# A change to a kernel

A Trainium2 kernel in raw Bass. Each change is traced through the code before it is run; then its result is given, and at the end why.

## The inputs

From the reference program:

~~~python
D_MODEL = 1024
BATCH = 1
SEQ = 256
DEPTH = 1
GRID_W = 64
CTX_LEN = 256
MIX_W = D_MODEL
F_GROUPS = 4
F_DIM = D_MODEL // 8
FOURIER_W = F_GROUPS * F_DIM
GDN_HEADS = 4
GDN_DK = D_MODEL // 8
GDN_DV = D_MODEL // 8
QK_W = GDN_HEADS * GDN_DK
V_W = GDN_HEADS * GDN_DV
IN_W = FOURIER_W + 2 * QK_W + 2 * V_W + 4 * GDN_HEADS
SHORT_CONV = 3
CHUNK = 64
D_FF = ((8 * D_MODEL // 3 + 127) // 128) * 128
EPS = 1e-6
DEPTH_2 = 2
N_MIXERS = 2
N_LAYERS_A = (DEPTH_2 + 1) // 2
N_LAYERS_B = DEPTH_2 // 2
PLE_DIM = 256
CONV_A_WIDTH = 3
D_RNN = D_MODEL
LRU_BLOCK = 256
N_LRU_BLOCKS = D_RNN // LRU_BLOCK
CONV_B_WIDTH = 4
RG_C = 8.0
N_GROUPS = 4
EXPERTS_PER_GROUP = 8
N_EXPERTS = N_GROUPS * EXPERTS_PER_GROUP
TOP_K = 2
D_EXPERT = 512
ROUTE_BLOCK = 128
_drawn_inputs = setup_inputs
def setup_inputs(seed=0):
    out = dict(first_inputs(seed))
    for name, value in second_inputs(seed + 1).items():
        if name != "x":
            out[name + "_2"] = value
    return out
def setup_inputs(seed=0):
    import zlib
    import numpy as np
    out = dict(_drawn_inputs(seed))
    spreads = {}
    factors = {'b_rgate_b_2': 59.177,
     'b_igate_b_2': 31.412,
     'b_router_group_2': 5.198,
     'b_router_expert_2': 4.119,
     'norm_ple_2': 3.757,
     'b_ple_gate_2': 31.043}
    for name, (base, spread) in spreads.items():
        noise = np.random.default_rng([zlib.crc32(name.encode()), seed]).standard_normal(out[name].shape)
        drawn = base * np.exp(spread * noise) if base else spread * noise
        out[name] = __import__('jax').numpy.asarray(drawn.astype(out[name].dtype))
    for name, factor in factors.items():
        out[name] = (out[name] * factor).astype(out[name].dtype)
    return out
~~~

## The kernel

This version passes the check below. Parts that the changes do not touch are left out, as marked.

~~~python
import math
import numpy as np
import concourse.bass as bass
from concourse import mybir
F32 = mybir.dt.float32
F32R = mybir.dt.float32r
I32 = mybir.dt.int32
U32 = mybir.dt.uint32
ALU = mybir.AluOpType
ACT = mybir.ActivationFunctionType
AX = mybir.AxisListType.X
P = 128
D = 1024
KT = D // P
SEQ = 256
# ... lines 16 to 22 left out
RG_C = 8.0
# ... lines 24 to 33 left out
EXPERT_SLOTS = 10
EXPERT_RINGS = (0, 1, None, None, None, None, 2, 4, 3, 5)
CHUNK = 4096
NEG = -1e30
# ... lines 38 to 43 stand in the diff
    for name, n in items:
        out[name] = (at, n)
        at += n
    return out, at
PARAMS, PARAMS_N = layout([
# ... lines 49 to 51 left out
    ("lam", 16), ("norm_ffn", 16), ("norm_ple", 16), ("b_ple", 16), ("norm_final", 8),
    ("w_router", 2 * KT * 36), ("b_router", 2 * 36),
])
CONSTS, CONSTS_N = layout([
    ("ident", P), ("upper", P), ("lower", P), ("strict", P), ("ones", P), ("sel", P), ("iota", SLOTS), ("iota1", SLOTS), ("eps", 1),
# ... lines 57 to 59 left out
DENSE = [("ada0", 4, CHUNK), ("w_in", 5, CHUNK), ("fourier", 1, FOURIER_N), ("ada1", 4, CHUNK), ("ada2", 4, CHUNK), ("w_out", 2, CHUNK), ("w_up", 11, CHUNK),
         ("w_down", 8, FT * P), ("w_in_a", 6, CHUNK), ("w_out_a", 2, CHUNK), ("moe0", 0, 0), ("ple0", 2, CHUNK),
         ("w_in_b", 2, CHUNK), ("gates", 2, CHUNK), ("w_in_y", 2, CHUNK), ("w_out_b", 2, CHUNK), ("moe1", 0, 0),
         ("ple1", 2, CHUNK)]
N_DENSE = sum(count for _, count, _ in DENSE)
SPLIT = ("w_in", "w_out", "w_up", "w_down", "w_in_a", "w_out_a", "ple0", "w_in_b", "w_in_y", "ple1")
# ... lines 66 to 72 stand in the diff
def expert_loads(place):
    return len(range(place, EXPERT_CHUNKS, EXPERT_SLOTS))
def place_of(q):
# ... lines 76 to 87 left out
def plan():
    first, n, use, at = {}, 0, {}, 0
    for name, count, _ in DENSE:
        first[name] = n
        n += RING if name.startswith("moe") else count
    for name, count in USES:
        use[name] = at
        at += count
    free = {}
    for part in range(3):
        for c in range(4):
            free[first[f"ada{part}"] + c] = ("dense_full", ada_use(use, part, max(0, 2 * c - 1)) + 1)
    for c, last in enumerate((4, 8, 10, 12, 14)):
        free[first["w_in"] + c] = ("dense_full", use["kv"] + last)
# ... lines 102 to 112 left out
    for layer in range(2):
# ... lines 114 to 125 left out
    for name, count, _ in DENSE:
# ... lines 127 to 156 left out
        for half in range(2):
# ... lines 158 to 163 left out
FIRST, USE, FREE, SLOT, ARRIVAL, LOAD_AFTER, SPLITS, HIGH_SLOT, HIGH_AFTER, LOW_DONE, HALVED = plan()
# ... lines 165 to 171 left out
SEMAPHORES = [
# ... lines 173 to 185 left out
    "ple_w_load", "half_full", "ple_mm", "ple_sb", "emb_ready", "lru_log", "lru_r", "lru_exp", "lru_var", "lru_sqrt", "fin_ready",
# ... lines 187 to 189 left out
def build(nc, t):
    S = {name: nc.alloc_semaphore(name) for name in SEMAPHORES}
    rounded = {}
    def both_ways(name, shape):
        tensor = nc.alloc_sbuf_tensor(name, shape, F32)
# ... lines 195 to 200 left out
    bank = [nc.alloc_psum_tensor(f"bank{b}", [P, 512], F32) for b in range(8)]
    hT = nc.alloc_sbuf_tensor("hT", [P, KT, SEQ], F32)
    xn = both_ways("xn", [P, KT, 2, SEQ])
    params = both_ways("params", [P, PARAMS_N])
    consts = nc.alloc_sbuf_tensor("consts", [P, CONSTS_N], F32)
    work = both_ways("work", [P, WORK_N])
    mod = nc.alloc_sbuf_tensor("mod", [P, 48, 2], F32)
    gains = nc.alloc_sbuf_tensor("gains", [P, 5, KT], F32)
    spare = both_ways("spare", [P, CHUNK])
    flag = nc.alloc_sbuf_tensor("flag", [P, 1], I32)
    def par(name, a=0, size=None):
        at, n = PARAMS[name]
        return params[:, at + a:at + (n if size is None else a + size)]
    def con(name):
        at, n = CONSTS[name]
        return consts[:, at:at + n]
    def wk(name, size=None, off=0):
        at, n = WORK[name]
        return work[:, at + off:at + off + (size or n)]
    def flat(at, n):
        assert at + n <= WORK_N
        return work[:, at:at + n]
    ident, ones, strict = con("ident"), con("ones"), con("strict")
# ... lines 224 to 274 left out
    yT = flat(0, 2048).rearrange("p (k t) -> p k t", k=KT)
# ... lines 276 to 299 left out
    rstd_sb = flat(19552, SEQ)
    def rt(at, n):
        return flat(6728 + at, NH * n).rearrange("p (u c) -> p u c", u=NH)
    gsb = flat(2048, 2048).rearrange("p (k t) -> p k t", k=KT)
# ... lines 304 to 309 stand in the diff
        return pT[:, layer] if b == 1 else sq1[:, 2 * b:2 * b + 2]
    weighted, weighted_high, h_sq = (flat(at, 2048).rearrange("p (k t) -> p k t", k=KT) for at in (17504, 0, 4096))
    in_a_high, rstd_sq = flat(6144, 2048).rearrange("p (k t) -> p k t", k=KT), bank[5][:, 0:SEQ]
    high_store = [r[:] for r in ring]
    uu = yg = flat(2048, 2048).rearrange("p (k t) -> p k t", k=KT)
    rr = [flat(4096 + 2048 * d, 2048).rearrange("p (k t) -> p k t", k=KT) for d in range(2)]
    th, gi = ([flat(8192 + 1024 * (2 * i + d), 6144).rearrange("p (f k t) -> p f k t", f=6, k=4)[:, 0:5:4] for d in range(2)]
              for i in range(2))
    def row_of(x, j):
        return x[:, j // 4, j % 4]
    a_sq = [xnT, sq1]
    nls = flat(17408, 16)
    nlt = [flat(17424 + 16 * i, 16) for i in range(5)]
    xh2 = wk("dtmp").rearrange("p (k s t) -> p k s t", k=KT, s=2)
    cath = wk("ktok").rearrange("p (k t) -> p k t", k=KT)
    prodh = flat(10240, FT * SEQ).rearrange("p (f t) -> p f t", f=FT)
    yh = flat(4096, 2048).rearrange("p (k t) -> p k t", k=KT)
    xh = sq1
# ... lines 328 to 331 left out
    expert_slots = [([ring[r][:]], f"slot_full{r}") if r is not None else others[p] for p, r in enumerate(EXPERT_RINGS)]
    def transfers(q):
        return TOGETHER if q >= EXPERT_CHUNKS - 2 else len(expert_slots[q % EXPERT_SLOTS][0])
    def expert_arrived(eng, layer, q):
# ... lines 336 to 339 left out
        else:
            before = ARRIVAL[FIRST[f"moe{layer}"] + r] // 16 - 1
# ... lines 342 to 346 left out
    def arrived(eng, n, half=1):
# ... lines 348 to 352 left out
    def parts_of(n):
        size = FT * P if FIRST["w_down"] <= n < FIRST["w_down"] + 8 else CHUNK
# ... lines 355 to 360 left out
    def _(sp):
        def load(n, src, size):
            if LOAD_AFTER[n]:
                sem, value = LOAD_AFTER[n]
                sp.wait_ge(S[sem], value)
            sp.dma_start(ring[SLOT[n]][:, 0:size], src).then_inc(S[f"slot_full{SLOT[n]}"], 16)
        sp.dma_start(ctxT, t["ctx"]).then_inc(S["token_load"], 16)
        sp.dma_start(hT[:], t["x"]).then_inc(S["token_load"], 16)
        seen = 0
        for name, count, size in DENSE:
            base = FIRST[name]
            if not name.startswith("moe"):
                if name == "w_out_b":
                    up = t["w_up"][1].rearrange("e (p j) f -> e p (j f)", j=KT)
                    sp.wait_ge(S["dense_full"], USE["in_b"] + 2)
# ... lines 376 to 382 left out
            gate, up = (t[w][layer].rearrange("e (p j) f -> e p (j f)", j=KT) for w in ("w_gate", "w_up"))
            down = t["w_down"][layer].rearrange("e (p j) f -> e p (j f)", j=4)
            weights = (gate, up, down)
            def expert(q, only=None):
# ... lines 387 to 395 left out
                for x, out in enumerate(parts):
# ... lines 397 to 403 left out
                    else:
                        sp.dma_start(out, weights[kind][first + y][:, size * x:size * x + size]).then_inc(S[full], 16)
            def load_embedding():
                sp.wait_ge(*((S["h_ready"], KT), (S["dense_full"], USE["out_b"]))[layer])
                sp.dma_start(ple_w, t["dense"][N_DENSE + layer][:, 0:2 * D]).then_inc(S["ple_w_load"], 16)
            def released_slots(places):
                for p in places:
                    name, value = LOAD_AFTER[base + EXPERT_RINGS[p]]
                    sp.wait_ge(S[name], value)
                    expert(p)
            if layer == 0:
                load_embedding()
                sp.wait_ge(S["h_ready"], 2 * KT)
# ... lines 417 to 419 left out
            else:
# ... lines 421 to 423 left out
                sp.wait_ge(S["lru_mul"], 4)
                expert(2)
                sp.wait_ge(S["lru_mul"], KT)
                expert(3)
                released_slots((6, 7))
            sp.wait_ge(S["tok_mm"], 4 * (layer + 1))
            expert(5, 0)
            sp.wait_ge(S["ple_mm"], 4 * (layer + 1))
            expert(5, 1)
            by_tile = t["w_down"][layer].rearrange("e (j p) f -> e p j f", p=P)
            for q in range(EXPERT_SLOTS, EXPERT_CHUNKS):
                if place_of(q) == (QUADS - 1, 0, 0):
                    sp.wait_ge(S["route_ready"], layer + 1)
                    over = sp.value_load(flag[0:1, 0:1], min_val=0, max_val=1)
                    with sp.If(over > 0):
                        with sp.Fori(0, E) as e:
                            sp.wait_ge(S[f"ov_down{layer}"], e * 4 + 1)
                            for r, w in ((1, gate), (3, up)):
                                sp.dma_start(ring[r][:], w[e]).then_inc(S[f"ov_full{layer}"], 16)
                            sp.dma_start(ring[5][:].rearrange("p (j f) -> p j f", j=4), by_tile[e]).then_inc(S[f"ov_full{layer}"], 16)
                        sp.wait_ge(S[f"ov_down{layer}"], 4 * E + 1)
                        sp.nop()
                name, value = consumed_by(layer, q - EXPERT_SLOTS)
                sp.wait_ge(S[name], value)
                expert(q)
            n = FIRST[f"ple{layer}"]
# ... lines 450 to 460 stand in the diff
        count = {}
        def signal(ins, name):
            ins.then_inc(S[name], 1)
            count[name] = count.get(name, 0) + 1
            return count[name]
        def dense(n, tiles):
            if n >= BANKS:
                released(pe, n - BANKS)
            for a, b, products in tiles:
                for k, (w, x) in enumerate(products):
                    last = mm(bank[n % BANKS][:, a:b], w, x, start=k == 0, stop=k == len(products) - 1)
            assert signal(last, "dense_full") == n + 1
        def split_product(out, chunk, tile, x, k, n_k=KT, width=512, opens=True, closes=True):
            at = k * width + tile * P
            for j, (r, part) in enumerate(((HIGH_SLOT[chunk], 0), (HIGH_SLOT[chunk], 1), (SLOT[chunk], 0))):
                last = mm(out, rv(high_store[r][:, at:at + P]), rv(x[part][k]), start=opens and k == 0 and j == 0,
                          stop=closes and k == n_k - 1 and j == 2)
            return last
        def split_arrived(chunk, k, n_k=KT):
            if k in (0, n_k // 2):
                name, value = LOW_DONE[chunk, 0 if k == 0 else 1]
                pe.wait_ge(S[name], value)
        def dense_split(use, tiles, x, ready=None, n_k=KT, width=512):
            if use >= BANKS:
                released(pe, use - BANKS)
            n = x[0][0].shape[-1]
            for i, (chunk, tile) in enumerate(tiles):
                for k in range(n_k):
                    split_arrived(chunk, k, n_k)
                    if ready and i == 0:
                        pe.wait_ge(S[ready[0]], ready[1] + k)
                    last = split_product(bank[use % BANKS][:, n * i:n * i + n], chunk, tile, x, k, n_k, width)
                if n_k == FT and i == 0:
                    signal(last, "down_half")
            assert signal(last, "dense_full") == use + 1
# ... lines 496 to 521 left out
        def projection(stage, chunk, uses, x, ready, ahead=None, between=None, step=None, together=0):
            def tiles(b):
# ... lines 524 to 529 left out
        def sum_squares(tiles=range(KT), squared=sq1):
            for k in tiles:
                if k % 2 == 0:
                    pe.wait_ge(S["sq_ready"], 4 * (count.get("norms", 0) + 1) + k // 2 + 1)
                last = mm(bank[4][:, 0:SEQ], ones, squared[:, k], start=k == 0, stop=k == KT - 1)
            if tiles[-1] == KT - 1:
                signal(last, "ss_ready")
                count["norms"] = count.get("norms", 0) + 1
        n_normed = [1]
        pe.wait_ge(S["const_load"], 16)
        for k in range(KT):
            pe.wait_ge(S["sq_ready"], k // 2 + 1)
# ... lines 542 to 640 left out
        rates = glog.rearrange("p u c -> p (u c)")
# ... lines 642 to 698 left out
        for s in range(2):
            for pair in range(2):
                pe.wait_ge(S[("p5_act", "p5_dve")[pair]], s + 1)
# ... lines 702 to 794 left out
        def norm_input(tiles=range(KT), squared=sq1):
# ... lines 796 to 810 left out
        def token_sums(tiles):
            for k in tiles:
                if k % 2 == 0:
                    pe.wait_ge(S["sq_ready"], 4 * (count["norms"] + 1) + k // 2 + 1)
# ... lines 815 to 832 left out
        def moe(layer):
# ... lines 834 to 936 left out
            def up_or_gate(i, kind, out, sem):
# ... lines 938 to 949 left out
                ins.then_inc(S[sem], 1)
# ... lines 951 to 1007 left out
        def plain(n, use, k, x):
            w = arrived(pe, n, 2 * k // KT)
            pe.wait_ge(S["emb_ready"], plain.done + k + 1)
            for b in range(2):
                for i in range(2):
                    at = 512 * k + P * (2 * b + i)
                    last = mm(bank[(use + b) % BANKS][:, SEQ * i:SEQ * i + SEQ], w[:, at:at + P], x[:, k],
# ... lines 1015 to 1020 left out
        def ple(layer, scatter):
            def sums():
                pe.wait_ge(S["sq_added"], layer + 1)
                for k in range(4):
                    last = mm(bank[4][:, 0:SEQ], ones, ple_sq[:, k], start=k == 0, stop=k == 3)
                signal(last, "ss_ready")
                count["norms"] += 1
            n, use = FIRST[f"ple{layer}"], USE[f"ple{layer}"]
            for b in range(2):
                released(pe, use + b - BANKS)
            plain(n, use, 0, emb_x)
            scatter(QUADS - 1, (2, 3))
            for k in range(1, KT):
# ... lines 1034 to 1041 stand in the diff
        mixed = [[x[:, k] for k in range(KT)] for x in (weighted_high, weighted)]
        for b in range(2):
            released(pe, USE["in_b"] + b - BANKS)
        for k in range(KT):
            plain(FIRST["w_in_b"], USE["in_b"], k, in_b_x)
            if k == 5:
                sum_squares(range(4), h_sq)
        sum_squares(range(4, KT), h_sq)
        ready = next_input()
        for b in range(2, 4):
            dense_split(USE["in_b"] + b, [(FIRST["w_in_b"] + 1, (2 * b + i) % 4) for i in range(2)], mixed, None if b > 2 else ready)
        wr, wi = (arrived(pe, FIRST["gates"] + x) for x in range(2))
        for half in range(2):
            for i in range(KT * half, KT * half + KT):
# ... lines 1056 to 1059 left out
                dense(gate_use(i), [
                    (SEQ * x, SEQ * x + SEQ, [(w[:, at[k]:at[k] + P], uu[:, 2 * (j // 2) + k]) for k in range(2)])
                    for x, w in enumerate((wr, wi))])
            for b in range(2):
                dense_split(USE[f"in_y{half}"] + b, [(FIRST["w_in_y"] + half, 2 * b + i) for i in range(2)], mixed)
        def free_banks(uses):
            for b in uses:
                released(pe, USE["out_b"] + b - BANKS)
        def steps(uses, ks):
            for k in ks:
                pe.wait_ge(S["lru_mul"], k + 1)
                for b in uses:
                    w = arrived(pe, FIRST["w_out_b"] + b // 2)
                    for i in range(2):
                        at = k * 512 + (2 * b + i) % 4 * P
                        last = mm(bank[(USE["out_b"] + b) % BANKS][:, SEQ * i:SEQ * i + SEQ], w[:, at:at + P], rr[0][:, k],
                                  start=k == i == 0, stop=k == KT - 1 and i == 1)
                    if k == KT - 1:
                        assert signal(last, "dense_full") == USE["out_b"] + b + 1
# ... lines 1079 to 1083 left out
            steps((2, 3), (k,))
        steps((0, 1), (6, 7))
        steps((2,), (6, 7))
# ... lines 1087 to 1093 stand in the diff
        return ap.to_broadcast(shape)
    @block.scalar
    def _(act):
        count = {}
        def signal(ins, name):
            ins.then_inc(S[name], 1)
            count[name] = count.get(name, 0) + 1
            return count[name]
        def after(ins):
            act.wait_ge(S["act_step"], signal(ins, "act_step"))
        def free(ins, use):
            ins.then_inc(S[f"dense_free{use % BANKS}"], 1)
        def full(use):
            act.wait_ge(S["dense_full"], use + 1)
        def root(source, out, scale, sem, name):
            act.wait_ge(S[sem], count.get(sem + "s", 0) + 1)
            count[sem + "s"] = count.get(sem + "s", 0) + 1
            after(act.activation(out, source, ACT.Ln, bias=con("eps"), scale=scale))
            signal(act.activation(out, out, ACT.Exp, scale=-0.5), name)
        def squares(src, waits, out=sq1, sums=bank[4][:, 0:SEQ], rstd=bank[5][:, 0:SEQ]):
            functions(LN_EXP)
            for i, (sem, value) in enumerate(waits):
                act.wait_ge(S[sem], value)
                signal(act.activation(out[:, 2 * i:2 * i + 2], src[:, 2 * i:2 * i + 2], ACT.Square), "sq_ready")
            root(sums, rstd, 1.0 / D, "ss_ready", "rstd_ready")
        def split_half():
            n, half = SPLITS[count.get("halves", 0) // 2], count.get("halves", 0) % 2
            count["halves"] = count.get("halves", 0) + 1
            w = arrived(act, n, half)
            if HIGH_AFTER[n]:
                sem, value = HIGH_AFTER[n]
                act.wait_ge(S[sem], value)
            a, b = parts_of(n)[half]
            signal(act.activation(rv(high_store[HIGH_SLOT[n]][:, a:b]), w[:, a:b], ACT.Copy), "w_high")
# ... lines 1128 to 1130 left out
        def high(out, x, gain=None):
            if gain is None:
                signal(act.activation(rv(out), x, ACT.Copy), "x_high")
            else:
                signal(act.activation(rv(out), x, ACT.Identity, scale=gain), "x_high")
        def scaled_input(at=None, out=xh):
            first = count.get("scaled", KT)
            count["scaled"] = first + KT
            for k in range(KT + 1):
                if k < KT:
# ... lines 1141 to 1144 left out
                    signal(act.activation(xnT[:, k], xnT[:, k], ACT.Identity, bias=mod[:, at + k, 0:1]), "act_step")
# ... lines 1146 to 1157 left out
        act.wait_ge(S["param_load"], 16)
        act.wait_ge(S["zeroed"], 1)
        signal(act.activation(c_cols[:, :, 0:2], par("c").rearrange("p (k m) -> p k m", k=KT), ACT.Silu), "c_cols")
        functions(LN_EXP)
        signal(act.activation(alog_e, par("a_log"), ACT.Exp), "ab_act")
        high(w_abh, par("w_ab"))
        act.wait_ge(S["const_load"], 16)
        act.wait_ge(S["token_load"], 32)
        for i in range(4):
            pair = slice(2 * i, 2 * i + 2)
            act.activation(sq2[:, pair, 0], ctxT[:, pair], ACT.Square)
            signal(act.activation(sq2[:, pair, 1], hT[:, pair], ACT.Square), "sq_ready")
        root(bank[4][:], bank[5][:], 1.0 / D, "ss_ready", "rstd_ready")
        split_half()
        for k in range(KT):
            act.wait_ge(S["xn_scaled"], k + 1)
            for s in range(2):
                last = act.activation(rv(xh2[:, k, s]), xn[:, k, s], ACT.Identity, bias=mod[:, k, 1 - s:2 - s])
            signal(last, "x_high")
            if k == 1:
                split_half()
# ... lines 1179 to 1201 left out
        signal(act.activation(gtmp[1], gtmp[1], ACT.Exp, scale=-1.0), "ab_act")
# ... lines 1203 to 1334 left out
        for i in range(4):
            for k in (2 * i, 2 * i + 1):
                act.wait_ge(S["h_ready"], 8 + k + 1)
                high(in_a_high[:, k], hT[:, k], par("norm_mix", k, 1))
            pair = slice(2 * i, 2 * i + 2)
            signal(act.activation(sq1[:, pair], hT[:, pair], ACT.Square), "sq_ready")
        split_next()
        act.wait_ge(S["ss_ready"], count["ss_readys"] + 1)
        count["ss_readys"] += 1
        after(act.activation(rstd_sb, bank[4][:, 0:SEQ], ACT.Ln, bias=con("eps"), scale=1.0 / D))
        act.activation(rstd_sq, rstd_sb, ACT.Exp, scale=-1.0)
        signal(act.activation(rstd_sb, rstd_sb, ACT.Exp, scale=-0.5), "rstd_ready")
# ... lines 1347 to 1361 left out
        def moe(layer):
# ... lines 1363 to 1394 left out
            for i in range(QUADS):
# ... lines 1396 to 1414 left out
                act.activation(weighed, bank[4][:, 0:SEQ], ACT.Identity, accum_out=slot_w).then_inc(S["slot_w"], 1)
                act.wait_ge(S["slot_w"], done + i + 1)
                for half in range(2):
                    act.wait_ge(S["down_mm"], 2 * (done + i) + half + 1)
                    act.activation(rv(y_high[half]), bank[6 + half][:], ACT.Identity, scale=slot_w).then_inc(S["y_high"], 1)
                    if (i, half) == (QUADS - 1, 0):
                        embedding_inputs(layer, range(4))
        def embedding_inputs(layer, tiles):
            for k in tiles:
                act.wait_ge(S["scat_add"], (layer + 1) * 4 * QUADS - 3 + k // 2)
                signal(act.activation(emb_x[:, k], hT[:, k], ACT.Identity, scale=par("norm_ple", 8 * layer + k, 1)), "emb_ready")
        def ple(layer):
            embedding_inputs(layer, range(4, KT))
            for i in range(4):
                signal(act.activation(ple_sq[:, 2 * i:2 * i + 2], hT[:, 2 * i:2 * i + 2], ACT.Square), "sq_ready")
# ... lines 1430 to 1452 stand in the diff
            high(weighted_high[:, k], hT[:, k], par("norm_mix", 8 + k, 1))
        functions(LN_EXP)
        root(bank[4][:, 0:SEQ], rstd_sb, 1.0 / D, "ss_ready", "rstd_ready")
        act.wait_ge(S["lru_log"], 1)
        signal(act.activation(nlt[1], nlt[1], ACT.Exp, scale=-1.0), "lru_exp")
        split_next()
        def gate_functions(i):
            j, d = i // 2, i % 2
            n = gate_use(i)
            full(n)
            signal(act.activation(rr[d][:, j], bank[n % BANKS][:, 0:SEQ], ACT.Sigmoid, bias=par("b_rg", 8 * d + j, 1)), "lru_r")
            free(act.activation(row_of(gi[d], j), bank[n % BANKS][:, SEQ:512], ACT.Sigmoid, bias=par("b_ig", 8 * d + j, 1)), n)
        def tangent(i):
            j, d = i // 2, i % 2
            act.wait_ge(S["lru_r"], i + 1)
            return act.activation(row_of(th[d], j), rr[d][:, j], ACT.Tanh, scale=nls[:, 8 * d + j:8 * d + j + 1])
        act.wait_ge(S["lru_log"], 2)
        for half in range(2):
            part = slice(4 * half, 4 * half + 4)
# ... lines 1472 to 1478 left out
            act.wait_ge(S["lru_log"], 2 + KT * half + KT)
            for d in range(2):
                signal(act.activation(rr[d][:, part], a_sq[d][:, part], ACT.Exp), "lru_exp")
            for d in range(2):
                act.wait_ge(S["lru_exp"], 4 * half + d + 2)
                signal(act.activation(a_sq[d][:, part], rr[d][:, part], ACT.Square), "lru_exp")
            if half == 0:
                split_half()
# ... lines 1487 to 1491 left out
            for b in range(2):
                pair = slice(4 * half + 2 * b, 4 * half + 2 * b + 2)
# ... lines 1494 to 1566 left out
        for layer in range(2):
# ... lines 1568 to 1578 left out
    def _(dve):
        v = nc.vector
        count = {}
        def signal(ins, name):
            ins.then_inc(S[name], 1)
            count[name] = count.get(name, 0) + 1
            return count[name]
        def after(ins):
            dve.wait_ge(S["dve_step"], signal(ins, "dve_step"))
        def free(ins, use):
            ins.then_inc(S[f"dense_free{use % BANKS}"], 1)
# ... lines 1590 to 1601 left out
        def weights_low(n, halves=(0, 1)):
            for half in halves:
                a, b = parts_of(n)[half]
                dve.wait_ge(S["w_high"], highs_before(n) + half + 1)
                w = ring[SLOT[n]][:, a:b]
                count["w_low_dve"] = count.get("w_low_dve", 0) + 1
                assert LOW_DONE[n, half] == ("w_low_dve", count["w_low_dve"])
                v.tensor_tensor(rv(w), w, rv(high_store[HIGH_SLOT[n]][:, a:b]), ALU.subtract).then_inc(S["w_low_dve"], 1)
# ... lines 1610 to 1620 left out
        def residual(gain, then=None):
            roots()
            for k in range(KT + 1):
                if then and k >= 3:
                    then(k - 3)
                if k < KT:
                    signal(v.scalar_tensor_tensor(tmp[:, k % 4], yT[:, k], gain(k), rstd, ALU.mult, ALU.mult), "dve_step")
                if k:
                    dve.wait_ge(S["dve_step"], count["dve_step"] - (1 if k < KT else 0))
                    signal(v.tensor_tensor(hT[:, k - 1], hT[:, k - 1], tmp[:, (k - 1) % 4], ALU.add), "h_ready")
        def log1p(z, e, scratch):
            a, b = scratch
            after(v.tensor_scalar(a, e, 2.0, None, ALU.add))
            after(v.reciprocal(b, a))
            after(v.tensor_tensor(z, e, b, ALU.mult))
            after(v.tensor_tensor(a, z, z, ALU.mult))
            after(v.tensor_scalar(b, a, LOG1P[7], None, ALU.mult))
            for coefficient in LOG1P[6:0:-1]:
                after(v.scalar_tensor_tensor(b, b, coefficient, a, ALU.add, ALU.mult))
            after(v.scalar_tensor_tensor(z, b, 1.0, z, ALU.add, ALU.mult))
            after(v.tensor_scalar(z, z, 2.0, None, ALU.mult))
        def ada_step(part, m):
            first = USE[f"ada{part}"]
            if m < 4:
# ... lines 1645 to 1648 left out
                free(v.tensor_copy(ada_row[part][:, m % 2], x[:]), n)
            if m:
                n = first + min(2 * m, 7)
                x = full(n)[:].rearrange("p (i c) -> p i c", i=4)[:, :, 0:2]
                at = 4 * (4 * part + m - 1)
                free(v.tensor_tensor(mod[:, at:at + 4], x, bc(par("b_ada", at, 4), [P, 4, 2]), ALU.add), n)
        dve.wait_ge(S["param_load"], 16)
        low(par("w_ab"), w_abh, "dve_step")
        for m in range(5):
            ada_step(0, m)
        for n in (2, 4, 6, 7):
            released(dve, USE["ada0"] + n)
        for i, (tile, m, g) in enumerate(((8, 1, "g_pre_mix"), (8, 0, "g_pre_mix"))):
            last = v.scalar_tensor_tensor(gains[:, i], mod[:, tile:tile + 8, m], 1.0, par(g), ALU.add, ALU.mult)
# ... lines 1663 to 1665 left out
        for k in range(KT + 2):
            if k == 2:
                weights_low(FIRST["w_in"], (0,))
            if k == 4:
                weights_low(FIRST["w_in"], (1,))
            if k >= 2:
                count["highs"] += 1
                dve.wait_ge(S["x_high"], count["highs"])
                for s in range(2):
                    x = xn[:, k - 2, s]
                    ins = v.scalar_tensor_tensor(rv(x), x, mod[:, k - 2, 1 - s:2 - s], rv(xh2[:, k - 2, s]), ALU.add, ALU.subtract)
# ... lines 1677 to 1679 left out
            for s, src in enumerate((ctxT, hT)):
                ins = v.scalar_tensor_tensor(xn[:, k, s], src[:, k], gains[:, s, k:k + 1], bank[5][:, SEQ * s:SEQ * s + SEQ],
                                             ALU.mult, ALU.mult)
            signal(ins, "xn_scaled")
        def conv3(n, out, x, w):
            after(v.tensor_scalar(out, x, w(1), None, ALU.mult))
            a, b = slice(0, SEQ - 1), slice(1, SEQ)
            after(v.scalar_tensor_tensor(out[..., b], x[..., a], w(0), out[..., b], ALU.mult, ALU.add))
            ins = v.scalar_tensor_tensor(out[..., a], x[..., b], w(2), out[..., a], ALU.mult, ALU.add)
# ... lines 1689 to 1862 left out
        for f in range(FT):
# ... lines 1864 to 1867 left out
            for dy, dx in taps:
                r0, r1, c0, c1 = max(0, -dy), ROWS - max(0, dy), max(0, -dx), GRID_W - max(0, dx)
                dst = o[:, r0:r1, c0:c1]
                ins = v.scalar_tensor_tensor(dst, x[:, r0 + dy:r1 + dy, c0 + dx:c1 + dx],
# ... lines 1872 to 1898 left out
        for j in range(KT):
# ... lines 1900 to 1906 left out
            if j % 2:
                n = USE["in_a"] + 3 * (j // 2) + 2
                x = full(n)
                pair = slice((j - 1) % 4, (j - 1) % 4 + 2)
# ... lines 1911 to 1920 left out
        def add_output(stage, layer):
            for b in range(4):
                n = USE[stage] + b
                x = full(n)
                pair = slice(2 * b, 2 * b + 2)
# ... lines 1926 to 1930 left out
        def moe(layer):
# ... lines 1932 to 2034 left out
            def add(i, parts=range(4)):
                if done + i:
                    dve.wait_ge(S["scat_add"], 4 * (done + i))
                for q in parts:
                    dve.wait_ge(S["scat_mm"], 4 * (done + i) + q + 1)
                    pair = slice(2 * q, 2 * q + 2)
# ... lines 2041 to 2046 left out
            for i in range(QUADS):
# ... lines 2048 to 2064 left out
                for half in range(2):
                    dve.wait_ge(S["y_high"], 2 * (done + i) + half + 1)
                    ins = v.scalar_tensor_tensor(rv(y_low[half]), bank[6 + half][:].rearrange("p (k t) -> p k t", k=2), slot_w,
# ... lines 2068 to 2073 left out
        def ple(layer):
            for k in range(KT + 1):
                if k < KT:
                    signal(v.tensor_scalar(rv(ple_xh[:, k]), hT[:, k], par("norm_ple", 8 * layer + k, 1), None, ALU.mult), "dve_step")
                if k:
                    dve.wait_ge(S["dve_step"], count["dve_step"] - (1 if k < KT else 0))
                    signal(v.scalar_tensor_tensor(rv(xnT[:, k - 1]), hT[:, k - 1], par("norm_ple", 8 * layer + k - 1, 1),
                                                  rv(ple_xh[:, k - 1]), ALU.mult, ALU.subtract), "xn_ready")
            dve.wait_ge(S["sq_ready"], 4 * (7 + 3 * layer))
# ... lines 2083 to 2099 stand in the diff
        signal(v.scalar_tensor_tensor(nlt[1], x, -1.0, x, ALU.mult, ALU.max), "lru_log")
        weights_low(FIRST["w_in_b"] + 1, (1,))
        for k in range(KT):
            weighted_low(weighted[:, k], hT[:, k], par("norm_mix", 8 + k, 1), weighted_high[:, k])
        dve.wait_ge(S["lru_exp"], 1)
        log1p(nlt[2], nlt[1], nlt[3:5])
        after(v.tensor_scalar(nlt[0], par("lam"), -1.0, 0.0, ALU.mult, ALU.max))
        after(v.tensor_tensor(nlt[0], nlt[0], nlt[2], ALU.add))
        signal(v.tensor_scalar(nls, nlt[0], -RG_C, None, ALU.mult), "lru_log")
        dve.wait_ge(S["lru_log"], 2)
        def divided(out, n):
            free(v.tensor_tensor(out, full(n)[:].rearrange("p (k t) -> p k t", k=2),
                                 rstd_sb.unsqueeze(1).to_broadcast([P, 2, SEQ]), ALU.mult), n)
            released(dve, n)
        roots()
        for b in range(4):
            p = rr[0][:, 2 * b:2 * b + 2]
            divided(p, USE["in_b"] + b)
            for i in range(2):
                j = 2 * b + i
                x, o = p[:, i], uu[:, j]
                after(v.tensor_scalar(o, x, par("conv_b", 4 * j + 2, 1), par("conv_bias", j, 1), ALU.mult, ALU.add))
                after(v.scalar_tensor_tensor(o[:, 1:], x[:, :SEQ - 1], par("conv_b", 4 * j + 1, 1), o[:, 1:], ALU.mult, ALU.add))
                after(v.scalar_tensor_tensor(o[:, 2:], x[:, :SEQ - 2], par("conv_b", 4 * j, 1), o[:, 2:], ALU.mult, ALU.add))
                last = v.scalar_tensor_tensor(o[:, :SEQ - 1], x[:, 1:], par("conv_b", 4 * j + 3, 1), o[:, :SEQ - 1], ALU.mult, ALU.add)
            signal(last, "conv_ready")
            if b == 2:
                weights_low(FIRST["w_in_y"])
        back = slice(None, None, -1)
        def exponents(tiles):
            for i in tiles:
                j, d = i // 2, i % 2
                released(dve, gate_use(i))
                signal(v.tensor_scalar(a_sq[d][:, j], rr[d][:, j], nls[:, 8 * d + j:8 * d + j + 1], None, ALU.mult), "lru_log")
        def gated_input(d, half):
            return v.tensor_tensor(gi[d][:, half], gi[d][:, half], uu[:, 4 * half:4 * half + 4], ALU.mult)
        def variances(half):
            part = slice(4 * half, 4 * half + 4)
            for d in range(2):
                dve.wait_ge(S["lru_exp"], 4 * half + d + 4)
# ... lines 2140 to 2161 left out
        weights_low(FIRST["w_in_y"] + 1, (0,))
        increments(0)
        weights_low(FIRST["w_in_y"] + 1, (1,))
# ... lines 2165 to 2173 left out
        for j in range(4, KT):
            scans(j)
        add_output("out_b", 1)
# ... lines 2177 to 2185 stand in the diff
    k, n = w.shape
    return np.ascontiguousarray(w.reshape(k // P, P, n).transpose(1, 0, 2))
def columns(v):
    v = v.reshape(-1, P)
    return np.ascontiguousarray(v.T)
def constants():
# ... lines 2192 to 2195 left out
    parts = {
        "ident": np.eye(P), "upper": np.triu(np.ones((P, P))), "lower": np.tril(np.ones((P, P))),
        "strict": np.triu(np.ones((P, P)), 1), "ones": np.ones((P, P)), "sel": sel,
# ... lines 2199 to 2207 left out
    dft = {"cos_c": np.cos(c), "nsin_c": -np.sin(c), "cos_l": tiles(np.cos(l) * norm), "sin_l": tiles(np.sin(l) * norm)}
# ... lines 2209 to 2269 left out
~~~

## The check

Each version is built for the chip and then run in the instruction-level simulator with its race detector on. The run must end, and the outputs must be finite and agree with the reference within bounds. A version can fail by a data race, a semaphore race, a deadlock, NaN or inf, wrong values, a read of memory that it has not written, or a refusal by the build. The simulator fills memory that was never written with NaN and refuses most reads of bytes that still belong to an earlier tile.

## Change 1, to the kernel above

~~~diff
--- before.py
+++ after.py
@@ -38,6 +38,7 @@
 LN_EXP, SILU, SIGMOID, GELU, EXP, SQRT = (
     f"{n}_and_others" for n in ("natural_log_exp", "silu", "sigmoid", "gelu_apprx_tanh", "exp", "sqrt"))
 BANKS = 4
+OUT_PARTS = ((0, 3), (3, 6), (6, 8))
 LOG1P = [1.0 / (2 * i + 1) for i in range(8)]
 def layout(items):
     at, out = 0, {}
@@ -66,7 +67,7 @@
 USES = [("ada0", 8), ("kv", 8), ("q", 2), ("z", 2), ("u", 2), ("dft_w", 2), ("vtok", 4), ("ktok", 4), ("ada1", 3), ("dft_b", 4),
         ("ada1b", 5), ("ada2", 1), ("dft_y", 2), ("ada2b", 7),
         ("w_out", 4), ("up", FT), ("down", 4), ("in_a", 12), ("out_a", 4), ("ple0", 4), ("in_b", 4), ("gates0", 8), ("in_y0", 2), ("gates1", 8), ("in_y1", 2),
-        ("out_b", 4), ("ple1", 4)]
+        ("out_b", 4), ("ple1", 5)]
 def ada_use(use, part, i):
     first = (8, 3, 1)[part]
     return use[f"ada{part}"] + i if i < first else use[f"ada{part}b"] + i - first
@@ -304,6 +305,8 @@
     pT = flat(16384, 1024).rearrange("p (l k t) -> p l k t", l=2, k=2)
     emb_x, in_b_x = (spare[:, 2048 * i:2048 * i + 2048].rearrange("p (k t) -> p k t", k=KT) for i in range(2))
     ple_w, ple_sq, ple_xh = flat(17504, 2048), gsb, flat(8192, 2048).rearrange("p (k t) -> p k t", k=KT)
+    def gate_tiles(layer, b):
+        return (2 * b, 2 * b + 2) if layer == 0 or b < 3 else (b + 3, b + 4)
     def ple_y(layer, b):
         if b == 0:
             return flat(6400, 2 * 1208).rearrange("p (k t) -> p k t", k=2)[:, :, 0:SEQ]
@@ -450,11 +453,10 @@
             sp.wait_ge(S[LOAD_AFTER[n][0]], LOAD_AFTER[n][1])
             for (a, b), full in zip(parts_of(n), ("half_full", f"slot_full{SLOT[n]}")):
                 sp.dma_start(ring[SLOT[n]][:, a:b], t["dense"][seen][:, a:b]).then_inc(S[full], 16)
-        for half in range(2):
-            part = slice(4 * half, 4 * half + 4)
-            sp.wait_ge(S["fin_ready"], half + 1)
-            sp.dma_start(t["out"][:, part], yT[:, part]).then_inc(S["out_store"], 16)
-        sp.wait_ge(S["out_store"], 32)
+        for i, (a, e) in enumerate(OUT_PARTS):
+            sp.wait_ge(S["fin_ready"], i + 1)
+            sp.dma_start(t["out"][:, a:e], yT[:, a:e]).then_inc(S["out_store"], 16)
+        sp.wait_ge(S["out_store"], 16 * len(OUT_PARTS))
     @block.tensor
     def _(pe):
         mm = nc.tensor.matmul
@@ -1034,8 +1036,8 @@
                 plain(n, use, k, emb_x)
             sums()
             ready = next_input()
-            for b in range(2, 4):
-                dense_split(use + b, [(n + 1, (2 * b + i) % 4) for i in range(2)],
+            for b in range(2, 4 + layer):
+                dense_split(use + b, [(n + 1, j % 4) for j in range(*gate_tiles(layer, b))],
                             [[x[:, k] for k in range(KT)] for x in (ple_xh, xnT)], None if b > 2 else ready)
         moe.last_use = [USE["out_a"] + 3, USE["out_b"] + 3]
         ple(0, moe(0))
@@ -1087,7 +1089,12 @@
         routing_ahead(1)
         steps((3,), (6, 7))
         ple(1, moe(1))
-        sum_squares(squared=h_sq)
+        final = 4 * count["norms"]
+        for k, sem, value in ((0, "sq_added", 3), (1, "sq_added", 3), (4, "sq_ready", final + 3), (5, "sq_ready", final + 3),
+                              (6, "sq_ready", final + 4), (7, "sq_added", 4)):
+            pe.wait_ge(S[sem], value)
+            last = mm(bank[4][:, 0:SEQ], ones, h_sq[:, k], start=k == 0, stop=k == KT - 1)
+        signal(last, "ss_ready")
     def bc(ap, shape):
         for _ in range(len(shape) - len(ap.shape)):
             ap = ap.unsqueeze(len(ap.shape))
@@ -1430,23 +1437,40 @@
             split_next()
             root(bank[4][:, 0:SEQ], rstd_sb, 1.0 / D, "ss_ready", "rstd_ready")
             functions(SIGMOID)
-            for b in range(4):
+            def gate(b):
                 released(act, USE[f"ple{layer}"] + b)
-                for x in range(2):
-                    j = 2 * b + x
+                for j in range(*gate_tiles(layer, b)):
                     last = act.activation(gsb[:, j], gsb[:, j], ACT.Sigmoid, bias=par("b_ple", 8 * layer + j, 1))
                 signal(last, "gate_ready")
-                pair = slice(2 * b, 2 * b + 2)
+            def square(b):
                 act.wait_ge(S["h_ready"], 16 + 4 * layer + b + 1)
-                if layer == 0:
+                tiles = slice(*gate_tiles(layer, b))
+                signal(act.activation(h_sq[:, tiles], hT[:, tiles], ACT.Square), "sq_ready")
+            def normed(*tiles):
+                for k in tiles:
+                    act.activation(weighted[:, k], hT[:, k], ACT.Identity, scale=par("norm_final", k, 1))
+            if layer == 0:
+                for b in range(4):
+                    gate(b)
+                    act.wait_ge(S["h_ready"], 16 + b + 1)
                     for k in (2 * b, 2 * b + 1):
                         signal(act.activation(in_b_x[:, k], hT[:, k], ACT.Identity, scale=par("norm_mix", 8 + k, 1)), "emb_ready")
-                signal(act.activation(h_sq[:, pair], hT[:, pair], ACT.Square), "sq_ready")
-                if layer:
-                    for k in (2 * b, 2 * b + 1):
-                        act.activation(weighted[:, k], hT[:, k], ACT.Identity, scale=par("norm_final", k, 1))
-                elif b in (1, 2):
-                    split_half()
+                    square(b)
+                    if b in (1, 2):
+                        split_half()
+                return
+            gate(0)
+            gate(1)
+            square(0)
+            normed(0, 1)
+            square(1)
+            gate(2)
+            normed(2, 3)
+            gate(3)
+            square(2)
+            square(3)
+            normed(4)
+            gate(4)
         moe(0)
         ple(0)
         for k in range(KT):
@@ -2083,17 +2107,42 @@
             signal(v.tensor_tensor(ple_sq[:, 0:4], ple_sq[:, 0:4], ple_sq[:, 4:8], ALU.add), "sq_added")
             weights_low(FIRST[f"ple{layer}"] + 1)
             roots()
-            for b in range(4):
+            def logits(b):
                 n = USE[f"ple{layer}"] + b
                 x = full(n)
-                pair = slice(2 * b, 2 * b + 2)
-                g = gsb[:, pair]
-                free(v.tensor_tensor(g, x[:].rearrange("p (k t) -> p k t", k=2), rstd_sb.unsqueeze(1).to_broadcast([P, 2, SEQ]), ALU.mult), n)
+                a, e = gate_tiles(layer, b)
+                free(v.tensor_tensor(gsb[:, a:e], x[:, 0:SEQ * (e - a)].rearrange("p (k t) -> p k t", k=e - a),
+                                     rstd_sb.unsqueeze(1).to_broadcast([P, e - a, SEQ]), ALU.mult), n)
+            def added(b):
+                a, e = gate_tiles(layer, b)
+                g = gsb[:, a:e]
                 dve.wait_ge(S["gate_ready"], 8 * layer + b + 1)
-                after(v.tensor_tensor(g, g, ple_y(layer, b), ALU.mult))
-                signal(v.tensor_tensor(hT[:, pair], hT[:, pair], g, ALU.add), "h_ready")
-                if layer == 0 and b == 2:
-                    weights_low(FIRST["w_in_b"] + 1, (0,))
+                after(v.tensor_tensor(g, g, ple_y(layer, a // 2)[:, a % 2:a % 2 + e - a], ALU.mult))
+                signal(v.tensor_tensor(hT[:, a:e], hT[:, a:e], g, ALU.add), "h_ready")
+            if layer == 0:
+                for b in range(4):
+                    logits(b)
+                    added(b)
+                    if b == 2:
+                        weights_low(FIRST["w_in_b"] + 1, (0,))
+                return
+            logits(0)
+            logits(1)
+            added(0)
+            added(1)
+            logits(2)
+            dve.wait_ge(S["sq_ready"], 4 * (7 + 3 * layer) + 2)
+            signal(v.tensor_tensor(h_sq[:, 0:2], h_sq[:, 0:2], h_sq[:, 2:4], ALU.add), "sq_added")
+            added(2)
+            logits(3)
+            added(3)
+            logits(4)
+            added(4)
+            dve.wait_ge(S["h_ready"], count["h_ready"])
+            signal(v.tensor_tensor(h_sq[:, 7], hT[:, 7], hT[:, 7], ALU.mult), "sq_added")
+            for k in range(5, KT):
+                last = v.tensor_scalar(weighted[:, k], hT[:, k], par("norm_final", k, 1), None, ALU.mult)
+            after(last)
         moe(0)
         ple(0)
         x = par("lam")
@@ -2177,9 +2226,8 @@
         moe(1)
         ple(1)
         roots()
-        for half in range(2):
-            part = slice(4 * half, 4 * half + 4)
-            signal(v.tensor_tensor(yT[:, part], weighted[:, part], rstd_sb.unsqueeze(1).to_broadcast([P, 4, SEQ]), ALU.mult),
+        for a, e in OUT_PARTS:
+            signal(v.tensor_tensor(yT[:, a:e], weighted[:, a:e], rstd_sb.unsqueeze(1).to_broadcast([P, e - a, SEQ]), ALU.mult),
                    "fin_ready")
     ctx_block.__exit__(None, None, None)
 def tiles(w):
~~~

### Trace

1. The diff, in order.
 a. `OUT_PARTS` = (0,3), (3,6), (6,8).
 b. `USES`: `ple1` grows from 4 to 5 uses (semaphores `dense_full`, `dense_free*`).
 c. `gate_tiles(layer, b)`: tile ranges of `gsb`, `hT` and the banks.
 d. SP: three stores of `yT`, on `fin_ready` 1 to 3 and `out_store` 48.
 e. PE `ple`: layer 1 runs `dense_split` for b = 2, 3, 4.
 f. PE final sum: `sum_squares(squared=h_sq)` becomes six matmuls into `bank[4]`, waiting on `sq_added` and `sq_ready`.
 g. ACT `ple`: `gate`, `square`, `normed`, reordered for layer 1; they touch `gsb`, `h_sq`, `weighted`.
 h. DVE `ple`: `logits`, `added`, two new `h_sq` operations signalling `sq_added`, and `weighted` tiles 5 to 7.
 i. DVE tail: three `yT` products signalling `fin_ready`.

2. Item b. Does a fifth use shift any other stage? `ple1` is the last entry, so no later `USE` moves. Closed by the position in the list.

3. Item c. Layer 1 gives (0,2), (2,4), (4,6), (6,7), (7,8). All eight tiles are covered once. Layer 0 keeps pairs.

4. Item e. For b = 2, j = 4, 5 gives chunk tiles 0, 1; b = 3 gives tile 2; b = 4 gives tile 3. The old code used `(2 * b + i) % 4`, which were tiles 0, 1, 2, 3 in the same order. The fifth use lands on the bank of the first (`BANKS` = 4), and `released(pe, use - BANKS)` makes PE wait for `free` of use 0. DVE issues `logits(0)` first, before any wait that depends on use 4, so there is no cycle. `signal(last, "dense_full") == use + 1` holds, since one signal is made per use.

5. Item h, gates. For b = 3, `x[:, 0:SEQ * 1]` covers the one tile PE wrote. `ple_y(layer, a // 2)[:, a % 2:...]` gives `ple_y(1, 3)[:, 0:1]` for tile 6 and `[:, 1:2]` for tile 7. `gate_ready` in layer 1 is awaited at 9 to 13, and ACT makes five signals in that order. Each `gate(b)` waits for the `free` of `logits(b)`. DVE then reads `g` after `gate_ready`. This closes.

6. `h_ready` in layer 1. ACT `square(b)` waits for 21 + b. DVE `added(0)` to `added(4)` make it 21 to 25. Square(3) at 24 covers tile 6. `normed(4)` comes after the wait for 23, which covers tiles 4 and 5. DVE waits for its own 25 before squaring tile 7. Closed.

7. Is there a cycle between ACT and DVE? DVE needs `sq_ready` 42 before `added(2)`. ACT makes square(0) and square(1) after `gate(1)`, needing only `added(0)` and `added(1)`, which DVE issued earlier. `gate(2)` needs `logits(2)`, issued before that wait. `gate(3)` needs `logits(3)`, after `added(2)`, which needs `gate(2)`. No cycle.

8. Values of `sq_ready`. ACT's `ple(1)` first makes four `ple_sq` squares, and DVE waits `4 * (7 + 3 * layer)` = 40 before adding them. The next ACT squares need `h_ready` signals that DVE makes only after that wait. For the wait to be reachable and to cover the fourth square, the count after those squares is exactly 40. So square(0) makes 41, square(1) 42, square(2) 43 and square(3) 44. The new DVE wait `4 * (7 + 3 * layer) + 2` = 42 agrees.

9. Item f: what is `final`? The code sets `final = 4 * count["norms"]`. The helper it replaces waits `4 * (count.get("norms", 0) + 1) + k // 2 + 1`. So `norms` leaves the first norm out, as `count.get("norms", 0)` and the `+ 1` show; `token_sums` has the same `+ 1`. Old final waits had to be met by a total of 44: 4 * (norms + 1) + 4 ≤ 44, hence norms ≤ 9. Checking at `w_in_b`: the squares after `ple(0)` are 29 to 32 (DVE waits 28 for `ple(0)`), so the wait 4 * (norms + 1) + 1 = 29 gives norms = 6 there. The `w_in_b` sum makes 7, a norm in the second layer makes 8 (its four squares are the ones between 32 and 36), and `sums()` of `ple(1)` makes 9. Some of these increments are in omitted lines, but the bound norms ≤ 9 does not need them. Hence `final` is at most 36.

10. The final matmuls by hand:
 - k = 0, 1: `sq_added` ≥ 3. The two `ple` adds make 1 and 2, and the DVE add into `h_sq[:, 0:2]` makes 3. That follows `sq_ready` 42. Ordered.
 - k = 4, 5: `sq_ready` ≥ 39. This was met when the `ple_sq` squares finished. Their writer square(2) makes 43.
 - k = 6: `sq_ready` ≥ 40. Also already met. Its writer square(3) makes 44.
 - k = 7: `sq_added` ≥ 4. Ordered after DVE's square of tile 7.

11. Does something else order k = 4 after square(2)? The k = 0 wait on `sq_added` 3 implies only `sq_ready` 42 and DVE's work through `logits(2)`. PE's own previous work is `dense_split(use + 4)`, whose `released` needs only `logits(0)`. ACT's square(2) runs after `gate(3)`, which needs `added(2)` and `logits(3)`, all later than the `sq_added` 3 signal on DVE. The `sq_added` 4 wait, which comes after `added(4)` and hence `gate(4)`, stands after k = 4, 5 and 6 in the loop. Nothing orders PE's reads of `h_sq[:, 4]`, `[:, 5]` and `[:, 6]` after ACT's writes. The old helper waited for 43 and 44 for those tiles, so the removed call took the ordering with it. The Trainium skill's architecture overview says engines run in parallel and synchronise only through semaphores. This is an unordered read and write of the same SBUF bytes.

12. Are those bytes written earlier? `h_sq` is `flat(4096, 2048)`, shared with `rr[0]` and others, so stale finite data is likely there. A never-written read is not the expected symptom. The values would also be wrong if the read came first, but the race is the direct fault.

13. Other places, briefly. `bank[4]` reuse: k = 0 waits for `sq_added` 3, after DVE's `roots()`, hence after ACT read the previous sum. `weighted` tiles 0 to 4 come from ACT before its last root, whose signal DVE awaits in `roots()`; the skill gives ScalarE a strict FIFO. Tiles 5 to 7 end in `after(last)`. Items d and i agree: three `fin_ready` signals, three stores, 16 * 3 = 48. `yT` ends at 2048, where `gsb` begins.

14. Weighing. Gate tiles, banks, gate counts and output parts close. The `sq_ready` waits of the final sum are one norm (four signals) too low, so the reads of tiles 4 to 6 have no ordering with square(2) and square(3). This holds on every schedule. No earlier deadlock or build refusal was found. The forecast is a data race on `h_sq`, with wrong values as the lesser alternative.

Verdict before the run: it fails with a data race (chance of passing: 4 in 100).

### Result

The version failed with a data race.

~~~text
RaceCondition: Single-core race (core 0)
WRITE(work) without proper synchronization with prior op READ(work) which is PE instruction #6738, but this WRITE is only synchronized with PE instructions through #6711.
Prior Instruction I-8836 :  PE Matmult wait:S[sq_ready]>=39 out=[dt.float32@bank4_set:[[512, 128], [1, 256]]] in=[dt.float32@work_set+5120:[[19808, 128], [1, 256]], dt.float32@consts_set+512:[[833, 128], [1, 128]]] start_tensor_calc=False stop_tensor_calc=False tile_size=(128, 128) tile_position=(0, 0) 
Current Instruction I-10190 : ACT Activation wait:S[h_ready]>=23 out=[dt.float32@work_set+5120:[[19808, 128], [1, 512]]] in=[dt.float32@hT_set+1024:[[2048, 128], [1, 512]], 0, 1, 0] func=ActivationFunctionType.Square  update:S[sq_ready]++1
~~~

## Trying a fix

Steps 9 to 11 found this fault. The message's Matmult, waiting `sq_ready` 39, reads `work` at 5120, tile 4 of `h_sq`; the Activation waiting `h_ready` 23 is square(2), which makes 43. `final` came out as 36, four signals below the needed 40.

~~~diff
--- before.py
+++ after.py
@@ -1090,5 +1090,5 @@
         steps((3,), (6, 7))
         ple(1, moe(1))
-        final = 4 * count["norms"]
+        final = 4 * (count["norms"] + 1)
         for k, sem, value in ((0, "sq_added", 3), (1, "sq_added", 3), (4, "sq_ready", final + 3), (5, "sq_ready", final + 3),
                               (6, "sq_ready", final + 4), (7, "sq_added", 4)):
~~~

With `final` at 40, tiles 4 and 5 wait for 43 and tile 6 for 44, the signals of square(2) and square(3). ACT makes 44 in all without needing these matmuls, so no deadlock follows. Tiles 0, 1 and 7 keep their `sq_added` waits. The remaining risk is a second race behind this one, most likely in DVE's new writes to `h_sq` tile 7 or `weighted` tiles 5 to 7, whose earlier users partly stand in left-out lines. Chance of passing: 86 in 100.

The patched version passed the check.

The run confirms that raising `final` by one norm cures the fault: PE's reads of tiles 4 to 6 now follow their writers, and the check finds no second race; the patched version was not run on a chip. The waits add no more order than the data needs. The split gates, the mixed sum and the three stores all stay. The printed code shows no other place to mend.

## Why change 1 failed

The deciding rule comes from the code: a wait orders a read only if its value exceeds what signals before the writer already supply. Before the change, `sum_squares` protected these reads, since its formula counts one norm more than `count["norms"]` does. The sum could be wrong on a chip too: the Trainium skill's architecture page says engines meet only through semaphores, and the sum could take stale bytes.

The trace in hindsight. Steps 9 to 11 decided it, and they hold. Step 9 gave `norms` only as a bound, with increments in left-out lines; the printed wait fixes it at 9. Step 5 closes on left-out lines: DVE awaits `gate_ready` 9 to 13, so eight earlier signals are needed, while the printed layer 0 `ple` makes four. The kernel before the change passes with the same `8 * layer + b + 1` wait, and the change leaves layer 0 at four `gate_ready` signals; the patched version passes with it too. Tile 6's pair in step 11 is not named by the message, but the same arithmetic covers it. Step 12's wrong values were not seen, because the run stopped at the race. The trace named no second fault, and the patched version showed none.

To carry over. When a helper's call is unrolled by hand, carry over the helper's base count, including its `+ 1`, and check that each wait value can be met only once the writer of the bytes has signalled, unless something else orders the read.
